# A change to a kernel

A Trainium2 kernel in Tile for eight cores. Each change is traced through the code before it is run; then its result is given, and at the end why.

## The inputs

From the reference program:

~~~python
D_MODEL = 1024
BATCH = 1
SEQ = 256
DEPTH = 2
HEAD_DIM = 64
A_GROUPS = 4
A_CHUNK = 128
A_GROUP_DIM = 128
A_WIDTH = A_GROUPS * A_GROUP_DIM
B_PATTERNS = ((128, 1), (512, 4), (2048, 16))
B_GROUPS = len(B_PATTERNS)
B_HEADS_PER_GROUP = 4
B_WIDTH = B_GROUPS * B_HEADS_PER_GROUP * HEAD_DIM
B_OUT = B_HEADS_PER_GROUP * HEAD_DIM
B_QBLOCK = 128
C_HEADS = 8
C_WIDTH = C_HEADS * HEAD_DIM
C_QBLOCK = 128
N_BRANCH = 3
SPLIT_A = 2 * A_WIDTH
SPLIT_B = SPLIT_A + 3 * B_WIDTH
SPLIT_C = SPLIT_B + 3 * C_WIDTH
IN_COLS = SPLIT_C + N_BRANCH * D_MODEL
D_FF = 2816
EPS = 1e-6
kernel_name = "hybrid_gated_gmlp_dilated_stickbreaking_block"
_first_inputs = setup_float32
_narrow_inputs = setup_float32
~~~

The reference program's inputs, by name, type and shape, before any split over the cores:

~~~text
x: bfloat16 [1, 256, 1024]
ffn1_pre_g: bfloat16 [2, 1024]
ffn1_wi: bfloat16 [2, 1024, 5632]
ffn1_wo: bfloat16 [2, 2816, 1024]
ffn1_post_g: bfloat16 [2, 1024]
mix_pre_g: bfloat16 [2, 1024]
w_in: bfloat16 [2, 1024, 7936]
a_ln_g: bfloat16 [2, 512]
a_ln_b: bfloat16 [2, 512]
a_ws: bfloat16 [2, 4, 128, 128]
a_bs: bfloat16 [2, 4, 128]
w_pa: bfloat16 [2, 512, 1024]
w_pb: bfloat16 [2, 256, 1024]
w_pc: bfloat16 [2, 512, 1024]
w_o: bfloat16 [2, 1024, 1024]
mix_post_g: bfloat16 [2, 1024]
ffn2_pre_g: bfloat16 [2, 1024]
ffn2_wi: bfloat16 [2, 1024, 5632]
ffn2_wo: bfloat16 [2, 2816, 1024]
ffn2_post_g: bfloat16 [2, 1024]
~~~

## The kernel

This version passes the check below.

~~~python
from concourse import mybir, bass
BF = mybir.dt.bfloat16
F32 = mybir.dt.float32
I32 = mybir.dt.int32
ALU = mybir.AluOpType
ACT = mybir.ActivationFunctionType
AX = mybir.AxisListType
EPS = 1e-6
NEG = -1e30
SA, SB, SC = 1024, 3328, 4864
M8 = ("core_a", "core_b", "hbm")
def input_shard_spec():
    spec = {}
    for g in ("a_ln_g", "a_ln_b"):
        spec[g] = (None, M8)
    for w in ("w_pa", "w_pb", "w_pc"):
        spec[w] = (None, None, M8)
    spec["a_ws"] = (None, ("core_a", "core_b"), None, None)
    spec["a_bs"] = (None, ("core_a", "core_b"), None)
    return spec
def kernel(tc, ins, outs):
    nc = tc.nc
    out = outs[0]
    pid = nc.partition_id()
    with tc.sbuf_pool(name="sb", bufs=1) as pool, tc.sbuf_pool(name="wk", bufs=2) as wk, \
            tc.psum_pool(name="ps", bufs=1) as pp:
        Body(tc, nc, ins, out, pid, pool, wk, pp).run()
class Body:
    def __init__(s, tc, nc, ins, out, pid, pool, wk, pp):
        s.tc, s.nc, s.ins, s.out, s.pid, s.pool, s.wk, s.pp = tc, nc, ins, out, pid, pool, wk, pp
        s.n, s.bi, s.kept, s.live = 0, 5, {}, []
        s.chunks = []
        s.gs2 = s.T([1, 4], F32, 'gs2')
        s.gsb = s.T([1, 8], BF, 'gsb')
    def T(s, shape, dt, name):
        return s.pool.tile(shape, dt, name=name)
    def W(s, shape, dt, tag):
        s.n += 1
        return s.wk.tile(shape, dt, name=f"{tag}_{s.n}", tag=tag, bufs=2 if tag in ("gs", "th", "pp", "aa0", "aa1", "aa2", "xg", "xn", "ye", "q", "gg", "Rv", "eV") else 1)
    def bank(s, dt=F32, keep=False):
        s.n += 1
        assert len(s.kept) < 6
        while True:
            s.bi = (s.bi + 1) % 6
            if s.bi not in s.kept.values():
                break
        b = s.pp.tile([128, 512 if dt == F32 else 1024], dt, name=f"bk_{s.n}", tag=f"bk{s.bi}", bufs=1)
        if keep:
            s.kept[id(b)] = s.bi
            s.live.append(b)
        return b
    def free(s, *banks):
        for b in banks:
            del s.kept[id(b)]
    def sc(s, dt=F32):
        s.n += 1
        return s.pp.tile([128, 1024 if dt == F32 else 2048], dt, name=f"sc_{s.n}", tag="sc", bufs=1)
    def load_ffn(s, l, f):
        s.stage = 3 * l + f - (f == 1)
        nc, pid = s.nc, s.pid
        wi, wo = s.ins[f"ffn{f}_wi"], s.ins[f"ffn{f}_wo"]
        g = s.pool.tile([128, 8, 352], BF, name=f"wg{f}{l}", tag="wg", bufs=3)
        u = s.pool.tile([128, 8, 352], BF, name=f"wu{f}{l}", tag="wu", bufs=3)
        o = s.pool.tile([128, 3, 1024], BF, name=f"wo{f}{l}", tag="wo", bufs=3)
        def wic(dst, h, off):
            ks = slice(2 * h, 2 * h + 2)
            s.add(0.55, lambda: nc.sync.dma_start(out=dst[:, ks], in_=wi[l, 256 * h:256 * h + 256, bass.ds(pid * 352 + off, 352)].rearrange("(k p) c -> p k c", p=128)))
        for h in range(4):
            wic(g, h, 0)
            wic(u, h, 2816)
        def woc(j):
            n = 128 if j < 2 else 96
            s.add(0.73 if j < 2 else .55, lambda: nc.sync.dma_start(out=o[0:n, j], in_=wo[l, bass.ds(pid * 352 + 128 * j, n), :]))
        s.stage += .5
        for j in range(3):
            woc(j)
        return g, u, o
    def load_mix(s, l):
        s.stage = 3 * l + 1
        nc, pid, ins = s.nc, s.pid, s.ins
        w = s.pool.tile([128, 8, 1280], BF, name=f"win{l}", tag="win", bufs=1)
        src = ins["w_in"]
        def col(dst, base, n):
            s.add(0.73, lambda: nc.sync.dma_start(out=w[:, :, dst:dst + n], in_=src[l, :, bass.ds(base, n)].rearrange("(k p) c -> p k c", p=128)))
        def colh(dst, base, n, h):
            s.add(0.73, lambda: nc.sync.dma_start(out=w[:, 4 * h:4 * h + 4, dst:dst + n], in_=src[l, 512 * h:512 * h + 512, bass.ds(base, n)].rearrange("(k p) c -> p k c", p=128)))
        hd = (pid // 2) * 64
        col(512, pid * 64, 64)
        col(576, pid * 64 + 512, 64)
        col(128, hd + (SA + 768), 64)
        col(192, hd + (SA + 768 + 256), 64)
        col(0, hd + SA, 64)
        col(64, hd + (SA + 256), 64)
        col(384, hd + (SA + 768 + 512), 64)
        col(448, pid * 64 + (SB + 512), 64)
        col(256, hd + (SA + 512), 64)
        col(320, pid * 64 + SB, 64)
        s.stage += .1
        col(640, pid * 64 + (SB + 1024), 64)
        for g in range(3):
            col(704 + 64 * g, hd + (SA + 1536 + 256 * g), 64)
        for g in range(3):
            s.stage += .1
            for h in range(2):
                colh(896 + 128 * g, pid * 128 + (SC + 1024 * g), 128, h)
        s.stage += .1
        wac = s.T([128, 8, 128], BF, f"wac{l}")
        s.add(0.73, lambda: nc.sync.dma_start(out=wac[64:128], in_=ins["w_pc"][l].rearrange("(r p) c -> p r c", p=64)))
        s.add(0.73, lambda: nc.sync.dma_start(out=wac[0:64], in_=ins["w_pa"][l].rearrange("(r p) c -> p r c", p=64)))
        wb = s.T([64, 4, 128], BF, f"wb{l}")
        s.add(0.36, lambda: nc.sync.dma_start(out=wb[:], in_=ins["w_pb"][l].rearrange("(r p) c -> p r c", p=64)))
        wo = s.T([128, 1024], BF, f"wom{l}")
        s.add(0.73, lambda: nc.sync.dma_start(out=wo[:], in_=ins["w_o"][l, bass.ds(pid * 128, 128), :]))
        return w, wac, wb, wo
    def add(s, cost, fn):
        s.chunks.append((s.stage, cost, fn))
    def need(s, stage):
        while s.chunks and s.chunks[0][0] <= stage + .01:
            s.chunks.pop(0)[2]()
    def pump(s, us, gate=None, hops=1):
        if not s.chunks or us <= 0:
            return
        if gate is not None:
            d = s.gs2[0:1, 0:1] if gate.dtype == F32 else s.gsb[0:1, 0:1]
            s.nc.sync.dma_start(out=d, in_=gate)
            if hops > 1:
                s.nc.sync.dma_start(out=s.gs2[0:1, 2:3] if gate.dtype == F32 else s.gsb[0:1, 4:5], in_=d)
        while s.chunks and us >= s.chunks[0][1] / 2:
            us -= s.chunks[0][1]
            s.chunks.pop(0)[2]()
    GN = ("ffn1_pre_g", "mix_pre_g", "ffn2_pre_g", "mix_post_g", "ffn1_post_g", "ffn2_post_g")
    def setup(s):
        nc, ins = s.nc, s.ins
        nc.scalar.preload_act_table_set("exp_and_others")
        s.xs = s.first[0][:].rearrange("p a b -> p (a b)")[:, 0:2048].rearrange("p (t d) -> p t d", t=2)
        s.gx = s.T([96, 128], BF, "gx")
        for t in range(2):
            nc.sync.dma_start(out=s.xs[:, t], in_=ins["x"][0, 128 * t:128 * t + 128, :])
        nc.scalar.dma_start(out=s.gx[0:16], in_=ins["ffn1_pre_g"][:, :].rearrange("l (k p) -> (l k) p", k=8))
        s.pump(7.1)
        for i in range(1, 6):
            nc.scalar.dma_start(out=s.gx[16 * i:16 * i + 16], in_=ins[s.GN[i]][:, :].rearrange("l (k p) -> (l k) p", k=8))
        s.gl = s.T([1, 2, 64], BF, "gl")
        s.wb2 = s.T([2, 2, 128], BF, "wb2")
        s.ws = s.T([128, 2, 128], BF, "ws")
        nc.sync.dma_start(out=s.ws[:], in_=ins["a_ws"][:, 0].rearrange("l t q -> t l q"))
        nc.sync.dma_start(out=s.wb2[1:2], in_=ins["a_bs"][:, 0].rearrange("(o l) c -> o l c", o=1))
        nc.sync.dma_start(out=s.gl[:], in_=ins["a_ln_g"][:, :].rearrange("(o l) c -> o l c", o=1))
        s.zb = s.T([128, 512], BF, "zb")
        nc.vector.memset(s.zb[:], 0.0)
        s.lb2 = s.T([2, 2, 64], BF, "lb2")
        nc.vector.memset(s.lb2[:], 1.0)
        nc.sync.dma_start(out=s.lb2[0:1], in_=ins["a_ln_b"][:, :].rearrange("(o l) c -> o l c", o=1))
        s.pump(1.5)
        s.onesf = s.T([128, 128], F32, "onesf")
        nc.vector.memset(s.onesf[:], 1.0)
        s.zer = s.T([128, 384], F32, "zer")
        nc.vector.memset(s.zer[:], 0.0)
        s.idf = s.T([128, 128], F32, "idf")
        nc.gpsimd.affine_select(out=s.idf[:], in_=s.onesf[:], pattern=[[-1, 128]], compare_op=ALU.is_equal, fill=0.0, base=0, channel_multiplier=1)
        s.onesb = s.T([128, 128], BF, "onesb")
        nc.vector.memset(s.onesb[:], 1.0)
        s.mh = s.T([128, 2], F32, "mh")
        nc.vector.memset(s.mh[:], -0.5)
        s.idb = s.T([128, 128], BF, "idb")
        nc.vector.tensor_copy(s.idb[:], s.idf[:])
        b = s.bank()
        for _ in range(5):
            nc.tensor.matmul(b[:, 0:512], lhsT=s.zb[:, 0:128], rhs=s.zb[:], start=True, stop=True)
        s.mc = s.T([128, 384], BF, "mc")
        nc.vector.memset(s.mc[:], 0.0)
        dl = s.W([128, 384], I32, "cth")
        nc.gpsimd.iota(dl[:], pattern=[[-1, 384]], base=128, channel_multiplier=1)
        bm = s.W([128, 3, 384], BF, "gt")
        nc.gpsimd.affine_select(out=bm[:, 0], in_=s.zer[:], pattern=[[1, 384]], compare_op=ALU.is_ge, fill=NEG, base=0, channel_multiplier=-1)
        for g, d in ((1, 4), (2, 16)):
            md = s.W([128, 384], I32, "cu" if g == 1 else "pc")
            nc.vector.tensor_scalar(out=md[:], in0=dl[:], scalar1=d - 1, scalar2=None, op0=ALU.bitwise_and)
            nc.vector.tensor_scalar(out=bm[:, g], in0=md[:], scalar1=0, scalar2=NEG, op0=ALU.not_equal, op1=ALU.mult)
        s.bc = s.W([128, 3, 384], BF, "m1")
        for g in range(3):
            nc.gpsimd.affine_select(out=s.bc[:, g], in_=bm[:, g], pattern=[[-1, 384]], compare_op=ALU.is_ge, fill=NEG, base=128, channel_multiplier=1)
        for c in (0, 128):
            nc.gpsimd.affine_select(out=s.mc[:, c:c + 128], in_=s.zer[:, 0:128], pattern=[[1, 128]], compare_op=ALU.is_gt, fill=NEG, base=-127, channel_multiplier=1)
        s.pn = s.T([128, 5, 8], F32, "pn")
    def gains(s):
        nc = s.nc
        b = s.bank(BF)
        nc.tensor.transpose(b[:, 0:96], s.gx[:], s.idb[0:96, 0:96])
        gT = s.T([128, 6, 2, 8], F32, "gT")
        nc.scalar.copy(gT[:, 0:4].rearrange("p n l k -> p (n l k)"), b[:, 0:64])
        nc.scalar.mul(gT[:, 4:6].rearrange("p n l k -> p (n l k)"), b[:, 64:96], 0.5)
        s.pre = [gT[:, i % 3, i // 3] for i in range(6)]
        s.post = [gT[:, (4, 3, 5)[i % 3], i // 3] for i in range(6)]
        for i in range(5):
            nc.gpsimd.tensor_tensor(out=s.pn[:, i], in0=s.post[i], in1=s.pre[i + 1], op=ALU.mult)
    def row(s, g):
        return g.unsqueeze(2).to_broadcast([128, 8, 16])
    def setup2a(s):
        nc = s.nc
        s.bm = s.T([128, 3, 256], BF, "bmx")
        vp = nc.vector.partition_id()
        s.qb = vp % 2
        s.qoff = s.qb * 128
        for i, g in enumerate((0, 2, 1)):
            nc.vector.tensor_copy(s.bm[:, i], s.bc[:, g, bass.ds(128 - s.qoff, 256)])
    def mask_w(s):
        nc = s.nc
        s.wm = s.T([128, 2, 128], BF, "wm")
        for l in range(2):
            nc.gpsimd.affine_select(out=s.wm[:, l], in_=s.ws[:, l], pattern=[[-1, 128]], compare_op=ALU.is_ge, fill=0.0, base=0, channel_multiplier=1)
    def setup2b(s):
        nc = s.nc
        s.wT = s.T([128, 2, 128], BF, "wT")
        b = s.bank(BF)
        for l in range(2):
            nc.tensor.transpose(b[:, 128 * l:128 * l + 128], s.wm[:, l], s.idb[:])
        nc.scalar.copy(s.wT[:], b[:, 0:256].rearrange("p (l q) -> p l q", l=2))
        s.ga, s.ab = s.T([128, 2, 64], F32, "ga"), s.T([128, 2, 64], F32, "ab")
        b = s.bank()
        nc.tensor.matmul(b[:, 0:128], lhsT=s.onesb[0:1, :], rhs=s.gl[0:1].rearrange("o l c -> o (l c)"), start=True, stop=True)
        nc.scalar.mul(s.ga[:], b[:, 0:128].rearrange("p (l c) -> p l c", l=2), 0.5)
    def setup2c(s):
        nc = s.nc
        b = s.bank()
        nc.tensor.matmul(b[0:1, 0:256], lhsT=s.onesb[:, 0:1], rhs=s.wT[:], start=True, stop=True)
        nc.scalar.copy(s.wb2[0:1], b[0:1, 0:256].rearrange("p (l q) -> p l q", l=2))
    def setup2d(s):
        nc = s.nc
        b = s.bank()
        for l in range(2):
            nc.tensor.matmul(b[:, 64 * l:64 * l + 64], lhsT=s.wb2[:, l], rhs=s.lb2[:, l], start=True, stop=True)
        nc.scalar.mul(s.ab[:], b[:, 0:128].rearrange("p (l c) -> p l c", l=2), 0.5)
    def warm(s, n, ev):
        nc = s.nc
        b = s.bank()
        for _ in range(n):
            if ev.dtype == F32:
                nc.tensor.matmul(b[0:2, 0:128], lhsT=ev, rhs=s.idf[:], start=True, stop=True)
            else:
                nc.tensor.matmul(b[:, 0:512], lhsT=ev, rhs=s.zb[:], start=True, stop=True)
    def make_exchanges(s):
        names = []
        X, AG = [128, 2, 8, 128], [128, 8, 256]
        for i, k in enumerate(("f10", "m0", "f20", "f11", "m1", "f21")):
            if k[0] == "m":
                names += [(f"ln{k}", [128, 8, 4], F32, None), (f"ya{k}", [64, 8, 256], BF, "ya"), (f"yc{k}", AG, BF, "yc"),
                          (f"yb{k}", [64, 8, 128], BF, "yb")]
            names += [(f"y{t}{k}", [128, 8, 128], BF, f"y{t}") for t in range(2)]
            if i < 5:
                names += [(f"r{t}{k}", [128, 2], F32, f"r{k}") for t in range(2)]
                names += [(f"x{t}{k}", X, BF, f"xg{(i + 1) % 2}") for t in range(2)]
        names += [(f"o{t}", [128, 1024], BF, None) for t in range(2)]
        s.ex, bufs = {}, {}
        for i, (n, sh, dt, tag) in enumerate(names):
            tag = n if tag is None else tag
            if tag not in bufs:
                bufs[tag] = s.T(sh, dt, "r_" + tag)
            s.ex[n] = (i, bufs[tag])
        return len(names), [b[:] for b in bufs.values()]
    def send(s, name, src, dst=None, rows=False, a2a=False):
        i, buf = s.ex[name]
        o = buf[:] if dst is None else dst(buf)
        how = {"rearrange": "R p S f -> S p R f"} if a2a else {"repeat": "R p f -> S (R p) f" if rows else "R p f -> S p R f"}
        inc = s.cc.remote_dma_broadcast_einops(o, src, remote_sem=s.cc.sems[i], **how)
        s.cc.wait_inc(s.cc.sems[i], inc, acquire=[o])
        return buf
    def rsum(s, r, tag, n=2):
        o = s.W([128, n], F32, tag)
        s.nc.vector.tensor_reduce(out=o[:], in_=r[:].rearrange("p r f -> p f r"), axis=AX.X, op=ALU.add)
        return o
    def make_hl(s, t):
        nc, c = s.nc, slice(t, t + 1)
        nc.vector.tensor_copy(s.hi[:, c], s.Rc[:, c])
        nc.vector.tensor_tensor(out=s.lo[:, c], in0=s.Rc[:, c], in1=s.hi[:, c], op=ALU.subtract)
    def new_R(s, Rc):
        s.Rc, s.hi, s.lo = Rc, s.W([128, 2], BF, "hi"), s.W([128, 2], BF, "lo")
        s.Rb = s.W([128, 256], F32, "Rb")
    def bcast_R(s, b, *ts):
        nc = s.nc
        for t in ts:
            for v, e in ((s.hi, False), (s.lo, True)):
                nc.tensor.matmul(b[:, 128 * t:128 * t + 128], lhsT=v[:, t:t + 1].to_broadcast([128, 128]), rhs=s.idb[:], start=not e, stop=e)
        c = slice(128 * ts[0], 128 * ts[-1] + 128)
        nc.scalar.copy(s.Rb[:, c], b[:, c])
    def start(s):
        nc = s.nc
        X = s.first[2][:].rearrange("p a b -> p (a b)")[:, 0:2048].rearrange("p (t r c) -> p t r c", t=2, r=8)
        Xk = X.rearrange("p t r (c k) -> p t k r c", k=8)
        sq = s.first[1][:].rearrange("p a b -> p (a b)")
        st = s.T([128, 2], F32, "st0")
        bs = [s.bank(BF, keep=True) for _ in range(2)]
        for t in range(2):
            for k in range(8):
                nc.tensor.transpose(bs[t][:, 128 * k:128 * k + 128], s.xs[:, t, 128 * k:128 * k + 128], s.idb[:])
            if t == 0:
                b = s.bank(BF)
                nc.tensor.transpose(b[:, 0:8], s.gx[0:8], s.idb[0:8, 0:8])
                g8T = s.T([128, 8], F32, "g8T")
                nc.vector.tensor_copy(g8T[:], b[:, 0:8])
        def square(t):
            nc.scalar.activation(sq[:, 1024 * t:1024 * t + 1024], s.xs[:, t], ACT.Square, scale=1.0 / 32, accum_out=st[:, t:t + 1])
        s.warm(5, s.zb[:, 0:128])
        for h in range(4):
            ks = slice(2 * h, 2 * h + 2)
            nc.vector.tensor_tensor(out=Xk[:, 0, ks], in0=bs[0][:, 256 * h:256 * h + 256].rearrange("p (k r c) -> p k r c", k=2, r=8), in1=g8T[:, ks].unsqueeze(2).unsqueeze(3).to_broadcast([128, 2, 8, 16]), op=ALU.mult)
        for k in range(8):
            nc.scalar.activation(Xk[:, 1, k], bs[1][:, 128 * k:128 * k + 128].rearrange("p (r c) -> p r c", r=8), ACT.Copy, scale=g8T[:, k:k + 1])
        own = bass.ds(nc.vector.partition_id() * 16, 16)
        s.x = s.T([128, 2, 8, 16], F32, "x0")
        for t in range(2):
            square(t)
            nc.vector.tensor_copy(s.x[:, t], bs[t][:].rearrange("p (k c) -> p k c", k=8)[:, :, own])
        s.free(*bs)
        s.new_R(s.T([128, 2], F32, "Rc0"))
        V2 = s.T([128, 2], F32, "V2a")
        for t in range(2):
            nc.vector.tensor_scalar(out=V2[:, t:t + 1], in0=st[:, t:t + 1], scalar1=EPS, scalar2=None, op0=ALU.add)
            nc.gpsimd.tensor_tensor(out=s.Rc[:, t:t + 1], in0=V2[:, t:t + 1], in1=s.mh[:, t:t + 1], op=ALU.pow)
            s.make_hl(t)
        s.sel = s.T([128, 16], F32, "sel")
        nc.vector.tensor_copy(s.sel[:], s.idf[:, own])
        s.V2a = V2
        return X
    def own_V2(s):
        nc = s.nc
        b = s.bank()
        nc.tensor.matmul(b[0:16, 0:2], lhsT=s.sel[:], rhs=s.V2a[:], start=True, stop=True)
        s.eV = s.W([16, 2], F32, "eV")
        nc.vector.tensor_scalar(out=s.eV[:], in0=b[0:16, 0:2], scalar1=4 * EPS, scalar2=None, op0=ALU.mult)
    def make_xp(s, i):
        if i < 5:
            s.xp = s.W([128, 2, 8, 16], F32, "xp")
            for t in range(2):
                s.nc.gpsimd.tensor_tensor(out=s.xp[:, t], in0=s.x[:, t], in1=s.row(s.pre[i + 1]), op=ALU.mult)
    def partial(s, t, key, mats, us):
        nc = s.nc
        b = [s.bank(keep=True), s.bank(keep=True)]
        for j, (wt, a) in enumerate(mats):
            for k in range(8):
                nc.tensor.matmul(b[k // 4][:, 128 * (k % 4):128 * (k % 4) + 128], lhsT=wt[:, 128 * k:128 * k + 128], rhs=a, start=(j == 0 and k % 4 == 0), stop=(j == len(mats) - 1 and k % 4 == 3))
        ye = s.W([128, 8, 8, 16], BF, "ye")
        yk = ye[:].rearrange("p r k c -> p k r c")
        for h, e in ((0, nc.scalar.copy), (1, nc.vector.tensor_copy)):
            e(yk[:, 4 * h:4 * h + 4], b[h][:, 0:512].rearrange("p (k r c) -> p k r c", k=4, r=8))
        s.free(*b)
        s.send(f"y{t}{key}", ye[:].rearrange("p r k c -> p r (k c)"), a2a=True)
        s.pump(us, ye[0:1, 0, 4, 0:1])
    def residual(s, i, key, px0, px1):
        nc = s.nc
        last = i == 5
        eV, ox = s.eV, s.x
        xn = s.W([128, 2, 8, 16], BF if last else F32, "xfin" if last else "xn")
        q, Rv = s.W([16, 2], F32, "q"), s.W([16, 2], F32, "Rv")
        ys, yg, ygn, qb, sq = ([None] * 2 for _ in range(5))
        def k3(ap):
            return ap.rearrange("p (k c) -> p k c", k=8)
        def total(t):
            ys[t] = s.bank(keep=True)
            Y = s.ex[f"y{t}{key}"][1]
            for r in range(8):
                nc.tensor.matmul(ys[t][:, 0:128], lhsT=s.idb[:], rhs=Y[:, r, :], start=(r == 0), stop=(r == 7))
        def mean(sq):
            b = s.bank()
            for k in range(8):
                nc.tensor.matmul(b[0:16, 0:1], lhsT=sq[:, k], rhs=s.onesb[:, 0:1], start=(k == 0), stop=(k == 7))
            return b
        def square(t):
            sq[t] = s.W([128, 8, 16], BF, f"sq{t}")
            nc.scalar.activation(sq[t][:], k3(ys[t][:, 0:128]), ACT.Square, scale=1.0 / 32)
        def scaled(t, g, out):
            out[t] = s.W([128, 8, 16], F32, f"{'ygn' if out is ygn else 'yg'}{t}")
            nc.vector.tensor_tensor(out=out[t][:], in0=k3(ys[t][:, 0:128]), in1=s.row(g), op=ALU.mult)
            if out is yg:
                s.free(ys[t])
        def rs(t):
            b = mean(sq[t])
            v = s.W([16, 1], F32, f"v{t}")
            nc.vector.tensor_tensor(out=v[:], in0=b[0:16, 0:1], in1=eV[:, t:t + 1], op=ALU.add)
            nc.gpsimd.tensor_tensor(out=q[:, t:t + 1], in0=v[:], in1=s.mh[0:16, 0:1], op=ALU.pow)
        def bq(t):
            qb[t] = s.bank(keep=True)
            nc.tensor.matmul(qb[t][:, 0:16], lhsT=q[:, t:t + 1].to_broadcast([16, 128]), rhs=s.idf[0:16, 0:16], start=True, stop=True)
        def qrow(t):
            return qb[t][:, 0:16].unsqueeze(1).to_broadcast([128, 8, 16])
        def xsend(t):
            tm = s.W([128, 8, 16], F32, f"tm{t}")
            nc.vector.tensor_tensor(out=tm[:], in0=ygn[t][:], in1=qrow(t), op=ALU.mult)
            xg = s.W([128, 16, 8], BF, "xg")
            nc.vector.tensor_tensor(out=xg[:].rearrange("p c k -> p k c"), in0=tm[:], in1=s.xp[:, t], op=ALU.add)
            return s.send(f"x{t}{key}", xg[:].rearrange("p c k -> p (c k)"), lambda b: b[:, t])
        def xnew(t):
            tm = s.W([128, 8, 16], F32, f"tn{t}")
            nc.vector.tensor_tensor(out=tm[:], in0=yg[t][:], in1=qrow(t), op=ALU.mult)
            nc.vector.tensor_tensor(out=xn[:, t], in0=tm[:], in1=ox[:, t], op=ALU.add)
            s.free(qb[t])
        def stat(t):
            sx = s.W([128, 8, 16], BF, f"sx{t}")
            nc.scalar.activation(sx[:], xn[:, t], ACT.Square, scale=1.0 / 32)
            b = mean(sx)
            v = s.W([16, 1], F32, f"vx{t}")
            nc.vector.tensor_scalar(out=v[:], in0=b[0:16, 0:1], scalar1=EPS, scalar2=None, op0=ALU.add)
            nc.gpsimd.tensor_tensor(out=Rv[:, t:t + 1], in0=v[:], in1=s.mh[0:16, 0:1], op=ALU.pow)
            Rc = s.send(f"r{t}{key}", Rv[:, t:t + 1], lambda b: b[:, t:t + 1], rows=True)
            if i % 3 != 0:
                nc.vector.tensor_scalar(out=s.eV[:, t:t + 1], in0=v[:], scalar1=4 * EPS, scalar2=None, op0=ALU.mult)
            return Rc
        def finish(t):
            o = s.W([16, 1024], BF, f"of{t}")
            for h, e in ((0, nc.scalar.copy), (1, nc.vector.tensor_copy)):
                b = s.bank()
                for k in range(4):
                    nc.tensor.matmul(b[0:16, 128 * k:128 * k + 128], lhsT=xn[:, t, 4 * h + k], rhs=s.idb[:], start=True, stop=True)
                e(o[:, 512 * h:512 * h + 512], b[0:16, 0:512])
            O = s.send(f"o{t}", o[:], rows=True)
            nc.sync.dma_start(out=s.out[0, 128 * t:128 * t + 128, :], in_=O[:])
        z = s.zb[:, 0:128]
        if i % 3 == 1:
            s.warm(8, z)
        total(0)
        s.warm(2, z)
        square(0)
        if not last:
            scaled(0, s.pn[:, i], ygn)
        rs(0)
        scaled(0, s.post[i], yg)
        s.warm(3, z)
        bq(0)
        total(1)
        s.warm(1, z)
        square(1)
        if last:
            xnew(0)
            rs(1)
            scaled(1, s.post[i], yg)
            s.warm(1, z)
            finish(0)
            bq(1)
            xnew(1)
            s.warm(2, z)
            finish(1)
            return None
        X = xsend(0)
        s.pump(px0, q[0:1, 0:1])
        xnew(0)
        scaled(1, s.pn[:, i], ygn)
        rs(1)
        scaled(1, s.post[i], yg)
        s.eV = s.W([16, 2], F32, "eV")
        if i % 3 == 0:
            nc.gpsimd.memset(s.eV[:], 4 * EPS)
        s.warm(2, z)
        Rc = stat(0)
        s.warm(1, z)
        bq(1)
        xsend(1)
        s.x = xn
        xnew(1)
        s.new_R(Rc)
        def late():
            stat(1)
            s.pump(px1, Rv[0:1, 1:2])
        s.late = late
        return X
    def xk(s, X, k, t=None):
        a = X[:].rearrange("p t r (c k) -> p t (r c) k", k=8)
        return a[:, :, :, k] if t is None else a[:, t, :, k]
    def mm8(s, out, lhs, X, t=None):
        for k in range(8):
            s.nc.tensor.matmul(out, lhsT=lhs(k), rhs=s.xk(X, k, t), start=(k == 0), stop=(k == 7))
    def ffn(s, l, f, X, W, pumps, korder=False):
        nc = s.nc
        wg, wu, wo = W
        i = 3 * l + (0 if f == 1 else 2)
        s.need(3 * l + f - (f == 1))
        key = f"f{f}{l}"
        acts = {}
        M = (128, 128, 96)
        C = (slice(0, 128), slice(128, 256), slice(256, 352))
        def tanh(gs, m, n, tag):
            th = s.W([128, n], F32, tag)
            nc.scalar.activation(th[0:m], gs, ACT.Tanh, scale=0.5)
            return th
        def silu2(th, gs, m, n, tag):
            p = s.W([128, n], F32, tag)
            nc.vector.scalar_tensor_tensor(out=p[0:m], in0=th[0:m], scalar=1.0, in1=gs, op0=ALU.add, op1=ALU.mult)
            return p
        def out(j, t, p, u):
            m = M[j]
            a = acts[j, t] = s.W([128, 128], BF, f"aa{j}")
            nc.vector.tensor_tensor(out=a[0:m], in0=p, in1=u, op=ALU.mult)
        def down(t):
            s.partial(t, key, [(wo[0:M[j], j], acts[j, t][0:M[j]]) for j in range(3)], pumps[t])
        if korder:
            bgs, bus = [], []
            for j in range(3):
                bgs.append(s.bank(keep=True))
                bus.append(s.bank(keep=True))
            def part(h, j):
                for b, w in ((bgs[j], wg), (bus[j], wu)):
                    for k in (2 * h, 2 * h + 1):
                        nc.tensor.matmul(b[0:M[j], 0:256], lhsT=w[:, k, C[j]], rhs=s.xk(X, k), start=(k == 0), stop=(k == 7))
            for h, j in ((0, 0), (0, 1), (1, 0), (1, 1), (0, 2), (1, 2), (2, 0), (2, 1), (2, 2)):
                part(h, j)
            s.bcast_R(s.sc(), 0, 1)
            for j in range(3):
                part(3, j)
            for j in range(3):
                m = M[j]
                gs = s.W([128, 256], F32, "gs")
                nc.vector.tensor_tensor(out=gs[0:m], in0=bgs[j][0:m, 0:256], in1=s.Rb[0:m], op=ALU.mult)
                p = silu2(tanh(gs[0:m], m, 256, "th"), gs[0:m], m, 256, "pp")
                for t in range(2):
                    c = slice(128 * t, 128 * t + 128)
                    out(j, t, p[0:m, c], bus[j][0:m, c])
                s.free(bgs[j], bus[j])
                if j == 0:
                    s.pump(pumps[4], acts[0, 1][0:1, 0:1])
                    s.own_V2()
                    s.gains()
                    s.make_xp(i)
                    s.mask_w()
        else:
            def grp(b, c0, w, j, t):
                for k in range(8):
                    nc.tensor.matmul(b[0:M[j], c0:c0 + 128], lhsT=w[:, k, C[j]], rhs=s.xk(X, k, t), start=(k == 0), stop=(k == 7))
            for t in range(2):
                P = [s.bank(keep=True) for _ in range(3)]
                grp(P[0], 0, wg, 0, t)
                grp(P[0], 128, wg, 1, t)
                if t == 0:
                    s.late()
                    s.make_hl(0)
                s.bcast_R(s.sc(), t)
                grp(P[1], 0, wu, 0, t)
                grp(P[1], 128, wg, 2, t)
                Rt = s.Rb[:, 128 * t:128 * t + 128]
                gs = s.W([128, 256], F32, "gs")
                nc.vector.tensor_tensor(out=gs[:].rearrange("p (j c) -> p j c", j=2), in0=P[0][:, 0:256].rearrange("p (j c) -> p j c", j=2), in1=Rt.unsqueeze(1).to_broadcast([128, 2, 128]), op=ALU.mult)
                if t == 0:
                    s.make_hl(1)
                p = silu2(tanh(gs[:], 128, 256, "th"), gs[:], 128, 256, "pp")
                g2 = s.W([128, 128], F32, "gs2")
                nc.vector.tensor_tensor(out=g2[0:96], in0=P[1][0:96, 128:256], in1=Rt[0:96], op=ALU.mult)
                th2 = tanh(g2[0:96], 96, 128, "th2")
                out(0, t, p[:, 0:128], P[1][:, 0:128])
                p2 = silu2(th2, g2[0:96], 96, 128, "pp2")
                if t == 1:
                    s.need(3 * l + f - (f == 1) + .5)
                    down(0)
                grp(P[2], 0, wu, 1, t)
                grp(P[2], 128, wu, 2, t)
                out(1, t, p[:, 128:256], P[2][:, 0:128])
                out(2, t, p2[0:96], P[2][0:96, 128:256])
                s.free(*P)
                if t == 0:
                    s.make_xp(i)
            down(1)
        if korder:
            s.need(.5)
            for t in range(2):
                down(t)
            s.setup2a()
        return s.residual(i, key, *pumps[2:4])
    def mixer(s, l, X, W, pumps):
        nc = s.nc
        w, wac, wb, wo = W
        key = f"m{l}"
        s.need(3 * l + 1)
        def proj(b, c0, ks=range(8)):
            for k in ks:
                nc.tensor.matmul(b[:, 0:256], lhsT=w[:, k, c0:c0 + 128], rhs=s.xk(X, k), start=(k == 0), stop=(k == 7))
        vt = s.W([128, 2, 256], BF, "vt")
        av = s.W([128, 2, 128], F32, "av")
        qo = bass.ds(s.qoff, 128)
        t0, t1 = s.W([128, 128], BF, "t0"), s.W([128, 256], BF, "t1")
        t2, t3 = s.W([128, 256], BF, "t2"), s.W([128, 256], BF, "t3")
        r8, r16 = s.W([128, 1], F32, "r8"), s.W([128, 2], F32, "r16")
        bA, b1, b0 = (s.bank(keep=True) for _ in range(3))
        def tok(b, t, n, c0):
            for k in range(8):
                nc.tensor.matmul(b[:, n * t:n * t + n], lhsT=s.xk(X, k, t), rhs=w[:, k, c0:c0 + n], start=(k == 0), stop=(k == 7))
        b3, b2 = s.bank(keep=True), s.bank(keep=True)
        for t in range(2):
            tok(bA, t, 128, 512)
            for b, c0 in ((b1, 128), (b0, 0), (b3, 384), (b2, 256)):
                s.mm8(b[:, 128 * t:128 * t + 128], lambda k: w[:, k, c0:c0 + 128], X, t)
            if t == 0:
                s.late()
                s.make_hl(0)
                s.make_hl(1)
                s.bcast_R(s.bank(), 0, 1)
                nc.vector.tensor_scalar(out=r8[:], in0=s.Rc[:, bass.ds(s.qb, 1)], scalar1=0.125, scalar2=None, op0=ALU.mult)
                nc.vector.tensor_scalar(out=r16[:], in0=s.Rc[:], scalar1=1.0 / 16, scalar2=None, op0=ALU.mult)
                if l == 0:
                    s.setup2b()
            nc.scalar.activation(av[:, t], bA[:, 128 * t:128 * t + 128], ACT.Copy, scale=s.Rc[:, t:t + 1])
        x2 = s.W([128, 2, 128], F32, "vx2")
        nc.scalar.activation(x2[:], av[:], ACT.Square)
        nc.vector.tensor_tensor(out=t1[:], in0=b1[:, 0:256], in1=s.Rb[:], op=ALU.mult)
        wv = s.W([128, 2, 128], F32, "vw")
        nc.vector.tensor_scalar(out=wv[:], in0=x2[:], scalar1=0.044715, scalar2=1.0, op0=ALU.mult, op1=ALU.add)
        nc.vector.tensor_copy(t0[:], b0[:, qo])
        iv = s.W([128, 2, 128], F32, "vi")
        nc.vector.tensor_tensor(out=iv[:], in0=wv[:], in1=av[:], op=ALU.mult)
        tv = s.W([128, 2, 128], F32, "vth")
        nc.scalar.activation(tv[:], iv[:], ACT.Tanh, scale=0.7978845608028654)
        uv = s.W([128, 2, 128], F32, "uv")
        lst = s.T([128, 4], F32, f"lst{l}")
        nc.vector.tensor_tensor(out=t3[:], in0=b3[:, 0:256], in1=s.Rb[:], op=ALU.mult)
        nc.vector.scalar_tensor_tensor(out=uv[:], in0=tv[:], scalar=1.0, in1=av[:], op0=ALU.add, op1=ALU.mult)
        s.pump(pumps[0], uv[0:1, 0, 0:1])
        nc.vector.tensor_reduce(out=lst[:, 0:2], in_=uv[:, :, 64:128], axis=AX.X, op=ALU.add)
        nc.vector.tensor_copy(t2[0:64, 0:128], b2[0:64, qo])
        nc.scalar.copy(t2[64:128], b2[64:128, 0:256])
        s.free(bA, b1, b0, b3, b2)
        vq = s.W([128, 64], F32, "vq")
        for t in range(2):
            nc.scalar.activation(vq[:], uv[:, t, 64:128], ACT.Square, accum_out=lst[:, 2 + t:3 + t])
        lr = s.send(f"ln{key}", lst[:])
        pc = s.W([128, 386], F32, "pc")
        for c in (0, 129):
            nc.gpsimd.memset(pc[:, c:c + 1], 1.0)
        gu, au = s.W([128, 2, 64], F32, "a1"), s.W([128, 2, 64], F32, "a2")
        if l == 0:
            s.setup2c()
        sb = s.sc()
        order = (0, 2, 1)
        zc = s.bank(keep=True)
        bops = [(i, g) + (((t0, t1) if g < 2 else (t2, t3)) + (64 if g == 1 else 0,)) for i, g in enumerate(order)]
        nc.tensor.matmul(sb[:, 0:512], lhsT=s.idb[:], rhs=s.bm[:, 0:2], start=True, stop=False)
        nc.tensor.matmul(sb[:, 512:768], lhsT=s.idb[:], rhs=s.bm[:, 2], start=True, stop=False)
        nc.tensor.matmul(zc[:, 0:384], lhsT=s.idb[:], rhs=s.mc[:], start=True, stop=False)
        for i, g, qt, kt, p0 in bops:
            nc.tensor.matmul(sb[:, 256 * i:256 * i + 256], lhsT=qt[p0:p0 + 64, 0:128], rhs=kt[p0:p0 + 64, :], start=False, stop=(i > 0))
        nc.tensor.matmul(zc[:, 0:128], lhsT=t2[64:128, 0:128], rhs=t3[64:128, 127::-1], start=False, stop=False)
        nc.tensor.matmul(zc[:, 128:256], lhsT=t2[64:128, 128:256], rhs=t3[64:128, 255:127:-1], start=False, stop=False)
        nc.tensor.matmul(zc[:, 256:384], lhsT=t2[64:128, 128:256], rhs=t3[64:128, 127::-1], start=False, stop=True)
        if l == 0:
            s.setup2d()
        for t in range(2):
            nc.gpsimd.tensor_tensor(out=gu[:, t], in0=uv[:, t, 0:64], in1=s.ga[:, l], op=ALU.mult)
            nc.gpsimd.tensor_tensor(out=au[:, t], in0=uv[:, t, 0:64], in1=s.ab[:, l], op=ALU.mult)
        s.need(3 * l + 1.1)
        bV = s.bank(keep=True)
        for t in range(2):
            tok(bV, t, 256, 640)
        s.need(3 * l + 1.2)
        g0 = s.bank(keep=True)
        proj(g0, 896)
        th, u = s.W([128, 384], F32, "cth"), s.W([128, 384], F32, "cu")
        for cs, r in ((slice(128, 384), r16[:, 1:2]), (slice(0, 128), r16[:, 0:1])):
            nc.scalar.activation(th[:, cs], zc[:, cs], ACT.Tanh, scale=r)
            nc.scalar.activation(u[:, cs], th[:, cs], ACT.Copy, scale=-0.5, bias=0.5)
        s.free(zc)
        mx = s.W([128, 1], F32, "mx")
        nc.vector.tensor_reduce(out=mx[:], in_=sb[:, 0:768], axis=AX.X, op=ALU.max)
        nm = s.W([128, 1], F32, "nm")
        nc.vector.scalar_tensor_tensor(out=nm[:], in0=mx[:], scalar=-1.0, in1=r8[:], op0=ALU.mult, op1=ALU.mult)
        pe = s.W([128, 768], BF, "pe")
        sm = s.W([128, 1], F32, "bsum")
        nc.scalar.activation(pe[:], sb[:, 0:768], ACT.Exp, scale=r8[:, 0:1], bias=nm[:, 0:1], accum_out=sm[:, 0:1])
        ls = s.rsum(lr, "ls", 4)
        mm, msq, var, var2, rl = (s.W([128, 4 if n == "mm" else 2], F32, n) for n in ("mm", "msq", "var", "var2", "rl"))
        nc.gpsimd.tensor_scalar(out=mm[:], in0=ls[:], scalar1=1.0 / 512, scalar2=None, op0=ALU.mult)
        nc.gpsimd.tensor_tensor(out=msq[:], in0=mm[:, 0:2], in1=mm[:, 0:2], op=ALU.mult)
        nc.gpsimd.tensor_tensor(out=var[:], in0=mm[:, 2:4], in1=msq[:], op=ALU.subtract)
        nc.gpsimd.tensor_scalar(out=var2[:], in0=var[:], scalar1=0.0, scalar2=4 * EPS, op0=ALU.max, op1=ALU.add)
        nc.gpsimd.tensor_tensor(out=rl[:], in0=var2[:], in1=s.mh[:], op=ALU.pow)
        s.make_xp(3 * l + 1)
        nc.vector.tensor_tensor_scan(out=pc[:, 130:386], data0=u[:, 128:384], data1=s.zer[:, 0:256], initial=1.0, op0=ALU.mult, op1=ALU.add)
        nc.vector.tensor_tensor_scan(out=pc[:, 1:129], data0=u[:, 0:128], data1=s.zer[:, 0:128], initial=1.0, op0=ALU.mult, op1=ALU.add)
        ri = s.W([128, 1], F32, "ri")
        nc.vector.reciprocal(ri[:], sm[:])
        dgb = s.W([128, 128], BF, "dgb")
        nc.vector.tensor_scalar(out=dgb[:], in0=s.idf[:], scalar1=ri[:, 0:1], scalar2=None, op0=ALU.mult)
        for t in range(2):
            nc.scalar.activation(vt[:, t], bV[:, 256 * t:256 * t + 256], ACT.Copy, scale=s.Rc[:, t:t + 1])
        s.free(bV)
        pt = s.W([128, 768], BF, "pt")
        bts = [s.bank(keep=True), s.bank(keep=True)]
        for h in range(2):
            for i in range(3):
                ii = 3 * h + i
                nc.tensor.matmul(bts[h][:, 128 * i:128 * i + 128], lhsT=pe[:, 128 * ii:128 * ii + 128], rhs=dgb[:], start=True, stop=True)
        ca = s.W([128, 384], BF, "ca")
        nc.vector.tensor_tensor(out=ca[:, 383:127:-1], in0=pc[:, 129:385], in1=pc[:, 130:386], op=ALU.subtract)
        nc.vector.tensor_tensor(out=ca[:, 127::-1], in0=pc[:, 0:128], in1=pc[:, 1:129], op=ALU.subtract)
        vn = s.W([128, 2, 64], BF, "vn")
        for h in range(2):
            nc.scalar.copy(pt[:, 384 * h:384 * h + 384], bts[h][:, 0:384])
        for t in range(2):
            nc.vector.tensor_scalar(out=vn[:, t], in0=uv[:, t, 64:128], scalar1=mm[:, t:t + 1], scalar2=rl[:, t:t + 1], op0=ALU.subtract, op1=ALU.mult)
        s.free(*bts)
        s.need(3 * l + 1.3)
        g1 = s.bank(keep=True)
        proj(g1, 1024, range(4))
        bt = s.bank(BF)
        for i in range(3):
            nc.tensor.transpose(bt[:, 128 * i:128 * i + 128], ca[:, 128 * i:128 * i + 128], s.idb[:])
        svyb = s.sc()
        sv, yb = svyb[:, 0:512], svyb[:, 512:1024]
        for t in range(2):
            nc.tensor.matmul(sv[:, 64 * t:64 * t + 64], lhsT=s.wT[:, l], rhs=vn[:, t], start=True, stop=True)
        cat = s.W([128, 384], BF, "cat")
        nc.vector.tensor_copy(cat[:], bt[:, 0:384])
        for gi, g in enumerate(order):
            for t in range(2):
                i = 2 * gi + t
                nc.tensor.matmul(yb[0:64, 0:128], lhsT=vt[:, t, 64 + 64 * g:128 + 64 * g], rhs=pt[:, 128 * i:128 * i + 128], start=(i == 0), stop=(i == 5))
        pb = s.T([64, 128], BF, f"pb{l}")
        nc.scalar.copy(pb[:], yb[0:64, 0:128])
        YB = s.send(f"yb{key}", pb[:])
        payc = s.T([128, 256], BF, f"payc{l}")
        yc = s.bank()
        nc.tensor.matmul(yc[0:64, 0:128], lhsT=vt[:, 0, 0:64], rhs=cat[:, 0:128], start=True, stop=True)
        nc.tensor.matmul(yc[0:64, 128:256], lhsT=vt[:, 0, 0:64], rhs=cat[:, 128:256], start=True, stop=False)
        nc.tensor.matmul(yc[0:64, 128:256], lhsT=vt[:, 1, 0:64], rhs=cat[:, 256:384], start=False, stop=True)
        nc.scalar.copy(payc[64:128], yc[0:64, 0:256])
        YC = s.send(f"yc{key}", payc[64:128], lambda b: b[64:128])
        a1 = s.W([128, 2, 64], F32, "vq2")
        nc.vector.tensor_tensor(out=a1[:], in0=sv[:, 0:128].rearrange("p (t d) -> p t d", t=2), in1=gu[:], op=ALU.mult)
        a3 = s.W([128, 2, 64], BF, "a3")
        nc.vector.tensor_tensor(out=a3[:], in0=a1[:], in1=au[:], op=ALU.add)
        bt = s.bank(BF)
        for t in range(2):
            nc.tensor.transpose(bt[0:64, 128 * t:128 * t + 128], a3[:, t], s.idb[:])
        paya = s.T([64, 256], BF, f"paya{l}")
        nc.vector.tensor_copy(paya[:], bt[0:64, 0:256])
        YA = s.send(f"ya{key}", paya[:])
        s.pump(pumps[1], paya[0:1, 0:1])
        proj(g1, 1024, range(4, 8))
        s.need(3 * l + 1.4)
        g2 = s.bank(keep=True)
        proj(g2, 1152)
        gt = s.W([128, 3, 256], F32, "gt")
        for g, b in ((1, g1), (2, g2), (0, g0)):
            gg = s.W([128, 256], F32, "gg")
            nc.vector.tensor_tensor(out=gg[:], in0=b[:, 0:256], in1=s.Rb[:], op=ALU.mult)
            nc.scalar.activation(gt[:, g], gg[:], ACT.Tanh, scale=0.5)
        s.free(g0, g1, g2)
        s.need(3 * l + 1.5)
        pC, pB, pA = s.bank(), s.bank(), [s.bank(), s.bank()]
        for h in range(4):
            nc.tensor.matmul(pB[:, 0:256], lhsT=wb[:, h, :], rhs=YB[:, 2 * h:2 * h + 2, :], start=(h == 0), stop=(h == 3))
        for r in range(8):
            nc.tensor.matmul(pC[:, 0:256], lhsT=wac[64:128, r, :], rhs=YC[64:128, r, :], start=(r == 0), stop=(r == 7))
        T = (slice(0, 128), slice(128, 256))
        for t in range(2):
            for r in range(8):
                nc.tensor.matmul(pA[t][:, 0:128], lhsT=wac[0:64, r, :], rhs=YA[:, r, T[t]], start=(r == 0), stop=(r == 7))
        s.warm(4, s.zb[:, 0:128])
        m1 = s.W([128, 3, 256], F32, "m1")
        nc.vector.scalar_tensor_tensor(out=m1[:, 1], in0=gt[:, 1], scalar=1.0, in1=pB[:, 0:256], op0=ALU.add, op1=ALU.mult)
        m2 = s.W([128, 256], F32, "m2")
        m3 = s.W([128, 256], BF, "m3")
        for t in range(2):
            ts = T[t]
            nc.vector.scalar_tensor_tensor(out=m1[:, 0, ts], in0=gt[:, 2, ts], scalar=1.0, in1=pC[:, ts], op0=ALU.add, op1=ALU.mult)
            nc.vector.scalar_tensor_tensor(out=m1[:, 2, ts], in0=gt[:, 0, ts], scalar=1.0, in1=pA[t][:, 0:128], op0=ALU.add, op1=ALU.mult)
            nc.vector.tensor_tensor(out=m2[:, ts], in0=m1[:, 0, ts], in1=m1[:, 1, ts], op=ALU.add)
            nc.vector.tensor_tensor(out=m3[:, ts], in0=m2[:, ts], in1=m1[:, 2, ts], op=ALU.add)
        for t in range(2):
            s.partial(t, key, [(wo[:], m3[:, T[t]])], pumps[2 + t])
        return s.residual(3 * l + 1, key, *pumps[-2:])
    def run(s):
        n, bufs = s.make_exchanges()
        G = [list(range(8))]
        W = {}
        s.first = [s.pool.tile([128, 8, 352], BF, name=f"first{g}", tag=g, bufs=3) for g in ("wg", "wu")]
        s.first.append(s.pool.tile([128, 3, 1024], BF, name="firstwo", tag="wo", bufs=3))
        W["f1", 0] = s.load_ffn(0, 1)
        W["m", 0] = s.load_mix(0)
        W["f2", 0] = s.load_ffn(0, 2)
        P = PUMPS
        with s.tc.collective(replica_groups=G, shared_outs=bufs, sems=n) as cc, s.tc.manual_schedule():
            s.cc = cc
            s.setup()
            X = s.start()
            X = s.ffn(0, 1, X, W["f1", 0], P[0], True)
            W["f1", 1] = s.load_ffn(1, 1)
            X = s.mixer(0, X, W["m", 0], P[1])
            W["m", 1] = s.load_mix(1)
            W["f2", 1] = s.load_ffn(1, 2)
            X = s.ffn(0, 2, X, W["f2", 0], P[2])
            X = s.ffn(1, 1, X, W["f1", 1], P[3])
            X = s.mixer(1, X, W["m", 1], P[4])
            s.pump(99)
            X = s.ffn(1, 2, X, W["f2", 1], P[5])
PUMPS = ((0, 2.9, .7, 7, 2.9), (4.4, 2.9, 0, 1.4, .5, 5), (0, 1.1, .5, 5.5), (0, 1.1, .5, 7.3), (5, 2.2, 0, 1.1, 0, 0), (0, 0, 0, 0))
~~~

## The check

Each version is built for the chip and then run in the instruction-level simulator with its race detector on. The run must end, and the outputs must be finite and agree with the reference within bounds. A version can fail by a data race, a semaphore race, a deadlock, NaN or inf, wrong values, a read of memory that it has not written, or a refusal by the build. The simulator fills memory that was never written with NaN and refuses most reads of bytes that still belong to an earlier tile. Tile gives a tile its slot at its first write; tiles of one tag take their slots in the order in which the code first writes them, while other ready work may be reordered; a deadlock over slots is found when the kernel is built. The race detector takes semaphore waits and drains, with what follows from them, as order. Queue order serves between TensorE's matmuls and transposes, except in the row-tile case below; on another engine it does not order a compute instruction's write after an earlier compute instruction's read, whatever the distance. It also counts as data races, when nothing orders them, two engines on one PSUM bank and 32-partition quadrant, reads included; two matmuls from different row tiles of one tiling mode into one bank and quadrant; and two Pool instructions in which different Q7 cores both read or both write the same 16 partitions, the cores being counted from each operand's start partition. A wait on an engine's compute instruction covers its earlier compute instructions. Most reads of SBUF or PSUM bytes last written under another tensor's name are refused, padding included.

## Change 1, to the kernel above

~~~diff
--- before.py
+++ after.py
@@ -375,9 +375,7 @@
                 s.free(ys[t])
         def rs(t):
             b = mean(sq[t])
-            v = s.W([16, 1], F32, f"v{t}")
-            nc.vector.tensor_tensor(out=v[:], in0=b[0:16, 0:1], in1=eV[:, t:t + 1], op=ALU.add)
-            nc.gpsimd.tensor_tensor(out=q[:, t:t + 1], in0=v[:], in1=s.mh[0:16, 0:1], op=ALU.pow)
+            nc.gpsimd.tensor_scalar(out=q[:, t:t + 1], in0=b[0:16, 0:1], scalar1=eV[:, t:t + 1], scalar2=-0.5, op0=ALU.add, op1=ALU.pow)
         def bq(t):
             qb[t] = s.bank(keep=True)
             nc.tensor.matmul(qb[t][:, 0:16], lhsT=q[:, t:t + 1].to_broadcast([16, 128]), rhs=s.idf[0:16, 0:16], start=True, stop=True)
@@ -388,7 +386,9 @@
             nc.vector.tensor_tensor(out=tm[:], in0=ygn[t][:], in1=qrow(t), op=ALU.mult)
             xg = s.W([128, 16, 8], BF, "xg")
             nc.vector.tensor_tensor(out=xg[:].rearrange("p c k -> p k c"), in0=tm[:], in1=s.xp[:, t], op=ALU.add)
-            return s.send(f"x{t}{key}", xg[:].rearrange("p c k -> p (c k)"), lambda b: b[:, t])
+            X = s.send(f"x{t}{key}", xg[:].rearrange("p c k -> p (c k)"), lambda b: b[:, t])
+            s.pump((px0, px1)[t], xg[0:1, 0, 0:1])
+            return X
         def xnew(t):
             tm = s.W([128, 8, 16], F32, f"tn{t}")
             nc.vector.tensor_tensor(out=tm[:], in0=yg[t][:], in1=qrow(t), op=ALU.mult)
@@ -441,7 +441,6 @@
             finish(1)
             return None
         X = xsend(0)
-        s.pump(px0, q[0:1, 0:1])
         xnew(0)
         scaled(1, s.pn[:, i], ygn)
         rs(1)
@@ -459,7 +458,6 @@
         s.new_R(Rc)
         def late():
             stat(1)
-            s.pump(px1, Rv[0:1, 1:2])
         s.late = late
         return X
     def xk(s, X, k, t=None):
@@ -528,12 +526,14 @@
                 P = [s.bank(keep=True) for _ in range(3)]
                 grp(P[0], 0, wg, 0, t)
                 grp(P[0], 128, wg, 1, t)
-                if t == 0:
-                    s.late()
-                    s.make_hl(0)
-                s.bcast_R(s.sc(), t)
+                if t == 1:
+                    s.bcast_R(s.sc(), t)
                 grp(P[1], 0, wu, 0, t)
                 grp(P[1], 128, wg, 2, t)
+                if t == 0:
+                    s.make_hl(0)
+                    s.bcast_R(s.sc(), t)
+                    s.late()
                 Rt = s.Rb[:, 128 * t:128 * t + 128]
                 gs = s.W([128, 256], F32, "gs")
                 nc.vector.tensor_tensor(out=gs[:].rearrange("p (j c) -> p j c", j=2), in0=P[0][:, 0:256].rearrange("p (j c) -> p j c", j=2), in1=Rt.unsqueeze(1).to_broadcast([128, 2, 128]), op=ALU.mult)
@@ -787,4 +787,4 @@
             X = s.mixer(1, X, W["m", 1], P[4])
             s.pump(99)
             X = s.ffn(1, 2, X, W["f2", 1], P[5])
-PUMPS = ((0, 2.9, .7, 7, 2.9), (4.4, 2.9, 0, 1.4, .5, 5), (0, 1.1, .5, 5.5), (0, 1.1, .5, 7.3), (5, 2.2, 0, 1.1, 0, 0), (0, 0, 0, 0))
+PUMPS = ((0, 2.9, .7, 7.3, 2.9), (4.4, 2.9, 0, 1.4, .5, 5), (0, 1.1, .5, 5.5), (0, 1.1, .5, 8), (5, 2.2, 0, 1.1, 0, 0), (0, 0, 0, 0))
~~~

### Trace

1. The diff, hunk by hunk.
   - `rs(t)`: the tag `v{t}` and two instructions go (a VectorE add, a GpSimd pow). One `nc.gpsimd.tensor_scalar` replaces them, reading `b[0:16, 0:1]` and `eV[:, t:t + 1]` and writing `q[:, t:t + 1]`.
   - `xsend(t)`: after the send, a pump gated on `xg[0:1, 0, 0:1]` (BF) with budget `(px0, px1)[t]`.
   - `residual`: the pump gated on `q` goes.
   - `late`: the pump gated on `Rv` goes.
   - `ffn`, non-korder: for t=0, `late()` moves behind the groups in P[1], and `make_hl(0)` and `bcast_R` come before it. For t=1, `bcast_R` stays in place.
   - `PUMPS`: 7 becomes 7.3 and 7.3 becomes 8.

2. Hunk 1, operands first. The new line is `nc.gpsimd.tensor_scalar(out=q[:, t:t + 1], in0=b[0:16, 0:1], scalar1=eV[:, t:t + 1], scalar2=-0.5, ...)`. `q` is `s.W([16, 2], F32, "q")` and `eV` is `s.W([16, 2], F32, "eV")`; both come from `wk`, an SBUF pool. The scalar `eV[:, t:t+1]` is a [16, 1] fp32 column on partitions 0-15, matching the output. In which memory does `b` live?

3. `b = mean(sq[t])`. Inside `mean`: `b = s.bank()`, eight matmuls `nc.tensor.matmul(b[0:16, 0:1], ...)`, `return b`. `bank` does `b = s.pp.tile([128, 512 ...], dt, ..., tag=f"bk{s.bi}", bufs=1)`, and `pp` is `tc.psum_pool(name="ps", bufs=1)`. So `in0` is a PSUM operand: 16 partitions, one fp32 column of a 2 KiB bank. It could be nothing else, as a matmul writes it and TensorE writes only PSUM. No copy to SBUF lies between `mean` and the new instruction.

4. In the old code, the instruction that read the bank was `nc.vector.tensor_tensor(out=v[:], in0=b[0:16, 0:1], in1=eV...)`; GpSimd then read only `v` and `s.mh`, both SBUF. That VectorE instruction was the evacuation, and it is gone. The Trainium skill's PSUM page states that GpSimd has no PSUM read or write port, and that any GpSimd op with a PSUM operand fails the back end's BIR verifier. Could the engine be rerouted? The line names `nc.gpsimd` explicitly, not `nc.any`, so the operand stays on Pool.

5. Is the line reached? `run` calls `s.ffn(0, 1, ..., True)`, which returns `s.residual(0, key, ...)`. There `total(0)`, `square(0)`, `scaled(0, ...)` and `rs(0)` run without a branch around `rs`. The first trip is i=0, t=0; then `rs(1)`. A middle trip, i=3, makes both calls again. The last, i=5, calls `rs(0)` and, under `if last`, `rs(1)`. That makes 12 such instructions, every one with a PSUM `in0`. They are static Python, so all stand in the built kernel.

6. The arithmetic, had it been legal: (mean + eV)^-0.5 equals the old v^-0.5 with `mh` = -0.5. The values are not the issue.

7. Hunk 2. The gate `xg[0:1, 0, 0:1]` has dtype BF, so `pump` takes `s.gsb[0:1, 0:1]`, a [1, 8] BF tile from `__init__`. The read follows the write of all of `xg` by the VectorE add. Tag `xg` has two slots, and `xsend(0)` and `xsend(1)` take one each per residual. Does the gate DMA outlive the slot? Tile's release of a tile depends on all its accessors, the DMA included. The old gates on `q` and `Rv` were fp32 and went to `gs2`; nothing else reads `gs2` for values. This closes.

8. Hunks 3 and 4 move chunk issue earlier. Does an early pump pop chunks whose slot is held? Tag `wg` has bufs=3 and is written in the order first, f10, f20, f11, f21. f11, the fourth, needs the slot of `first`, whose last readers are in `start`, done long before. f21, the fifth, needs f10's slot, used in `ffn(0, 1)` only. Chunks for m1 and f21 are added after `mixer(0)` returns, and at `xsend(1)` inside that mixer the list holds none of them. `win` has bufs=1, and win1 is popped only after mixer 0's projections. `s.need` still pulls whatever was not pumped. No cycle appears.

9. Hunk 5. For t=0 `make_hl(0)` reads `s.Rc[:, 0:1]`, the received `r0`, sent by `stat(0)` in the preceding residual, before `ffn` began. So column 0 is sent before its reader without `late()`. `hi` and `lo` come from `new_R`. `bcast_R(s.sc(), 0)` touches column 0 only. Then `late()` runs `stat(1)`, which writes `Rv[:, 1:2]` and sends `r1` into column 1. `make_hl(1)` comes after the `gs` multiply, so behind `late()`. At t=1 `bcast_R` reads `hi[:, 1:2]`, which is already made. The order holds.

10. Banks during the moved `late()`: three are in `kept` as P, and `mean` takes one by `bank()`, skipping the kept ones. The count 3 is under the assert of 6, so a free index exists. The mixer still calls `late()` before its `make_hl` pair and is unaltered.

11. The `PUMPS` changes alter only how many chunk DMAs go early: 7 to 7.3 and 7.3 to 8 as `px1` of the two `f1` residuals. No address changes.

12. Weighing. The pump moves and the `late()` move close. The Pool read of a PSUM bank in `rs` stands on every path and in all 12 instances, and is met when the kernel is built, before any simulated step. The forecast is a refusal by the build, for an operand GpSimd is not allowed.

Verdict before the run: the build refuses it (chance of passing: 2 in 100).

### Result

The version was refused by the build.

~~~text
AssertionError: tensor_scalar on nc.gpsimd: op0=add and op1=pow must each be one of bypass, add, subtract, mult, max, min, is_equal, is_gt, is_ge, is_le, is_lt, the Pool engine's TENSOR_SCALAR op set (neuron-cc: NCC_IXCG966 "Instruction engine check failed (Pool)"; a bit-vector op pair is a Vector-engine-only form there, NCC_IBIR766). not_equal and the bit-vector ops run on nc.vector.tensor_scalar; divide, pow, mod and abs_max on neither engine's tensor_scalar
~~~

## Trying a fix

The message rejects the form of the new line in `rs`: `nc.gpsimd.tensor_scalar(... op0=ALU.add, op1=ALU.pow)`. `add` is in Pool's TENSOR_SCALAR set and `pow` is not; `divide, pow, mod and abs_max` run on neither engine's `tensor_scalar`. The trace missed this; steps 3 and 4 found a second fault in the line, `in0=b[0:16, 0:1]` lying in PSUM, out of GpSimd's reach. The message comes first, so that operand is not what it reports. A repair needs an engine with a PSUM port for the read of the bank and a permitted form for the power. Naming `nc.vector` in the fused line would still leave `pow`. Hence a VectorE `tensor_tensor` add into the SBUF tile `v`, then the GpSimd `tensor_tensor` pow with `s.mh`, as `start` does.

~~~diff
--- before.py
+++ after.py
@@ -376,5 +376,7 @@
         def rs(t):
             b = mean(sq[t])
-            nc.gpsimd.tensor_scalar(out=q[:, t:t + 1], in0=b[0:16, 0:1], scalar1=eV[:, t:t + 1], scalar2=-0.5, op0=ALU.add, op1=ALU.pow)
+            v = s.W([16, 1], F32, f"v{t}")
+            nc.vector.tensor_tensor(out=v[:], in0=b[0:16, 0:1], in1=eV[:, t:t + 1], op=ALU.add)
+            nc.gpsimd.tensor_tensor(out=q[:, t:t + 1], in0=v[:], in1=s.mh[0:16, 0:1], op=ALU.pow)
         def bq(t):
             qb[t] = s.bank(keep=True)
~~~

Both instructions and the tags `v0` and `v1` are those of the passing version, so the op set, the PSUM reader and the space total return to known ground. The risk is what the refusal hid: the gates on `xg`, the larger budgets and the later `late()`. Column 0 of `Rc` is announced before `make_hl(0)`, column 1 before `make_hl(1)`, three banks are kept, and pumped chunks wait for earlier accesses of their slots. A pass is likely. Chance of passing: 90 in 100.

The patched version passed the check.

The pass confirms that the refused line was the only fault the check finds, though the patched version was not run on a chip. The patch cures the fault and gives up only the fusion in `rs`; the moved pumps and the moved `late()` stay, none tested alone. "as `start` does" holds for the pow only: `start` adds with `tensor_scalar`, from SBUF.

## Why change 1 failed

An operation is legal per engine and per instruction form: the message grants Pool's `tensor_scalar` a closed set of ops. The kernel before the change kept its power in a GpSimd `tensor_tensor`, with the exponent read from `s.mh`, and that form passed. VectorE did the add and so was the engine that read the bank.

The operand has a rule of its own, from the Trainium skill's PSUM page: GpSimd cannot access PSUM. A build with a legal op but that operand was not run.

On a chip. The build refuses this version, so no program exists and nothing reaches a chip.

The trace in hindsight. The forecast was right, but by another cause than the message gives. Steps 3 to 5 settled on the right instruction for its PSUM operand.

Step 12 is false in "a refusal by the build, for an operand GpSimd is not allowed": the message refuses the operation, not the operand. Step 6 looked at the power's value and never asked whether `pow` is allowed in that instruction form.

Step 8 is false in "Hunks 3 and 4 move chunk issue earlier" for hunk 3: the `px0` pump keeps its place in the code, right after the send of `xsend(0)`, and its gate moves from `q` to `xg`, which is written later because it depends on `q`. Only the `px1` pump, taken out of `late()`, moves earlier. The recounts hold: 12 calls of `rs` (six residuals, two each), five `wg` tiles on three slots, and three kept banks when the moved `late()` runs.

The patched version keeps the moved pumps and the moved `late()`, so its pass supports the conclusions of steps 7 to 11, taken together.

To carry over. When a change puts a `tensor_scalar` on `nc.gpsimd`, by fusing two instructions or otherwise, check each op against that form's Pool op set as well as the memory of each operand; `pow` passing in `tensor_tensor` does not make it legal there.
